# A change to a kernel

A Trainium2 kernel in raw Bass for eight cores. Each change is traced through the code before it is run; then its result is given, and at the end why.

## The inputs

From the reference program:

~~~python
D_MODEL = 1024
BATCH = 8
SEQ = 4096
DEPTH = 1
HEAD_DIM = 64
DIL_GROUPS = ((128, 1), (512, 4), (2048, 16))
DIL_HEADS = 4
DIL_WIDTH = len(DIL_GROUPS) * DIL_HEADS * HEAD_DIM
DIL_OUT = DIL_HEADS * HEAD_DIM
SWA_Q_HEADS = 16
SWA_KV_HEADS = 2
SWA_REP = SWA_Q_HEADS // SWA_KV_HEADS
SWA_WINDOW = 128
SWA_Q_WIDTH = SWA_Q_HEADS * HEAD_DIM
SWA_KV_WIDTH = SWA_KV_HEADS * HEAD_DIM
N_ALIBI_HEADS = SWA_Q_HEADS + len(DIL_GROUPS) * DIL_HEADS
ATTN_BLOCK = 128
SPLIT_SIZES = (DIL_WIDTH, DIL_WIDTH, DIL_WIDTH, SWA_Q_WIDTH, SWA_KV_WIDTH, SWA_KV_WIDTH, D_MODEL, D_MODEL)
SPLIT_POINTS = tuple(sum(SPLIT_SIZES[:i + 1]) for i in range(len(SPLIT_SIZES) - 1))
IN_COLS = sum(SPLIT_SIZES)
N_EXPERTS = 32
TOP_K = 4
D_FF = 1024
SWIGLU_LIMIT = 7.0
SWIGLU_ALPHA = 1.702
MOE_BLOCK = 128
LN_EPS = 1e-5
DEEPNORM_ALPHA = (2 * DEPTH) ** 0.25
DEEPNORM_BETA = (8 * DEPTH) ** -0.25
NEG_INF = -1e30
def setup_inputs(seed: int = 0) -> dict:
    key = jax.random.key(seed)
    ks = jax.random.split(key, 20)
    f32 = jnp.float32
    beta = DEEPNORM_BETA
    col_scale = jnp.concatenate([
        jnp.ones((2 * DIL_WIDTH,), f32), jnp.full((DIL_WIDTH,), beta, f32),
        jnp.ones((SWA_Q_WIDTH + SWA_KV_WIDTH,), f32), jnp.full((SWA_KV_WIDTH,), beta, f32),
        jnp.ones((2 * D_MODEL,), f32)])
    nrm = lambda k, shape: jax.random.normal(k, shape, f32)
    return {
        "x": nrm(ks[0], (BATCH, SEQ, D_MODEL)),
        "w_in": nrm(ks[1], (DEPTH, D_MODEL, IN_COLS)) * (D_MODEL ** -0.5) * col_scale,
        "sinks": 0.5 * nrm(ks[2], (DEPTH, SWA_Q_HEADS)),
        "w_proj_a": nrm(ks[3], (DEPTH, DIL_OUT, D_MODEL)) * (DIL_OUT ** -0.5),
        "w_proj_b": nrm(ks[4], (DEPTH, SWA_Q_WIDTH, D_MODEL)) * (SWA_Q_WIDTH ** -0.5),
        "w_out": nrm(ks[5], (DEPTH, D_MODEL, D_MODEL)) * (D_MODEL ** -0.5) * beta,
        "ln1_g": 1.0 + 0.05 * nrm(ks[6], (DEPTH, D_MODEL)),
        "ln1_b": 0.02 * nrm(ks[7], (DEPTH, D_MODEL)),
        "router_w": nrm(ks[8], (DEPTH, D_MODEL, N_EXPERTS)) * (D_MODEL ** -0.5),
        "router_b": 0.01 * nrm(ks[9], (DEPTH, N_EXPERTS)),
        "w_gate": nrm(ks[10], (DEPTH, N_EXPERTS, D_MODEL, D_FF)) * (D_MODEL ** -0.5),
        "b_gate": 0.02 * nrm(ks[11], (DEPTH, N_EXPERTS, D_FF)),
        "w_up": nrm(ks[12], (DEPTH, N_EXPERTS, D_MODEL, D_FF)) * (D_MODEL ** -0.5),
        "b_up": 0.02 * nrm(ks[13], (DEPTH, N_EXPERTS, D_FF)),
        "w_down": nrm(ks[14], (DEPTH, N_EXPERTS, D_FF, D_MODEL)) * (D_FF ** -0.5) * beta,
        "b_down": 0.02 * nrm(ks[15], (DEPTH, N_EXPERTS, D_MODEL)),
        "ln2_g": 1.0 + 0.05 * nrm(ks[16], (DEPTH, D_MODEL)),
        "ln2_b": 0.02 * nrm(ks[17], (DEPTH, D_MODEL)),
    }
~~~

## The kernel

This version passes the check below. Parts that the changes do not touch are left out, as marked.

~~~python
import numpy as np
from contextlib import ExitStack
import concourse.bass as bass
import concourse.mybir as mybir
from concourse.bass_utils import run_bass_kernel_spmd
F32 = mybir.dt.float32
BF16 = mybir.dt.bfloat16
I32 = mybir.dt.int32
U32 = mybir.dt.uint32
AF = mybir.ActivationFunctionType
ALU = mybir.AluOpType
AX = mybir.AxisListType
S = 4096
D = 1024
NT = S // 128
NCORES = 8
ALPHA = 2.0 ** 0.25
LN_EPS = 1e-5
NEG = -1.0e30
NE = 32
CAP = 640
NB = CAP // 128
SG = CAP // 2
NSLOT = NE * CAP
# ... lines 25 to 28 left out
DIL = [1, 1, 4, 16]
def host_consts():
    ident = np.eye(128, dtype=np.float32)
# ... lines 32 to 34 left out
    for m, (maxd, scale) in enumerate(MASKS):
# ... lines 36 to 45 left out
def acc_count(bu):
    na = 0
# ... lines 48 to 50 left out
class Own:
    def __init__(self, sem):
        self.sem, self.n = sem, 0
    def mark(self, inst):
        inst.then_inc(self.sem, 1)
        self.n += 1
def build():
# ... lines 58 to 60 left out
    ident_d = nc.dram_tensor("ident", [128, 128], F32, kind="ExternalInput").ap()
# ... lines 62 to 66 left out
    wpa_d = nc.dram_tensor("w_proj_a", [256, D], F32, kind="ExternalInput").ap()
    wpb_d = nc.dram_tensor("w_proj_b", [D, D], F32, kind="ExternalInput").ap()
    wo_d = nc.dram_tensor("w_out", [D, D], F32, kind="ExternalInput").ap()
    lnp_d = nc.dram_tensor("lnp", [128, 4 * D], F32, kind="ExternalInput").ap()
    rw_d = nc.dram_tensor("router_w", [D, 32], F32, kind="ExternalInput").ap()
    rb_d = nc.dram_tensor("rb", [128, 32], F32, kind="ExternalInput").ap()
    cst_d = nc.dram_tensor("cst", [128, 320], F32, kind="ExternalInput").ap()
    wgate_d = nc.dram_tensor("w_gate", [32, D, D], F32, kind="ExternalInput").ap()
    wup_d = nc.dram_tensor("w_up", [32, D, D], F32, kind="ExternalInput").ap()
    wdown_d = nc.dram_tensor("w_down", [32, D, D], F32, kind="ExternalInput").ap()
    bgu_d = nc.dram_tensor("bgu", [128, 512], F32, kind="ExternalInput").ap()
# ... lines 78 to 84 stand in the diff
            return st.enter_context(nc.sbuf_tensor("sb_" + name, shape, dt))
        def ps(name, shape, dt, st=es):
            return st.enter_context(nc.psum_tensor("ps_" + name, shape, dt))
        def sem(name):
            return es.enter_context(nc.semaphore(name))
# ... lines 90 to 93 left out
        ident = sb("ident", [128, 128], F32)
        identb = sb("identb", [128, 128], BF16)
# ... lines 96 to 98 left out
        idx_all = sb("idx_all", [128, NT * 4], I32)
        gate_all = sb("gate_all", [128, NT * 4], F32)
        cst = sb("cst", [128, 320], F32)
        utri, ones_f, iota_e, ebase = cst[:, 0:128], cst[:, 128:256], cst[:, 256:288], cst[:, 288:320]
        pX = ExitStack()
        xT = sb("xT", [128, 8, S], BF16, pX)
        v_own = Own(sem("v_own"))
# ... lines 106 to 113 left out
        def sp_0(e):
            e.dma_start(out=ident[:], in_=ident_d).then_inc(d_ident, 16)
# ... lines 116 to 150 left out
        with ExitStack() as p1:
            QT = [sb("QT%d" % i, [128, S], BF16, p1) for i in range(2)]
# ... lines 153 to 177 left out
        def pool_1(e):
# ... lines 179 to 183 left out
            for ji, (g, p) in enumerate(JOBS):
                par = ji % 2
# ... lines 186 to 199 left out
        def pe_1(e):
# ... lines 201 to 227 left out
            for ji, (g, p) in enumerate(JOBS):
                par, r, n0 = ji % 2, DIL[g], first_group(ji)
# ... lines 230 to 279 left out
        def evac_to(n):
# ... lines 281 to 289 left out
            dst = QT[ji % 2] if k < 8 else KTd
# ... lines 291 to 295 left out
        def act_1(e):
            for ji, (g, p) in enumerate(JOBS):
                r = DIL[g]
                nbs = NT // r
                for n in range(0 if ji == 0 else first_group(ji), first_group(ji) + (8 if g == 0 else 24), 2):
                    e.wait_ge(s1_pj, n + 1)
                    dst, src = evac_to(n)
# ... lines 303 to 322 left out
        def dve_1(e):
            for ji, (g, p) in enumerate(JOBS):
# ... lines 325 to 327 left out
                for n in range(1 if ji == 0 else first_group(ji) + 1, first_group(ji) + (8 if g == 0 else 24), 2):
                    e.wait_ge(s1_pj, n + 1)
                    dst, src = evac_to(n)
# ... lines 331 to 333 left out
                for qb in range(NT + 1):
# ... lines 335 to 345 left out
                    if qb >= 1 and (qb - 1) % 2 == 1 and g != 1:
                        bu = (32 * ji + qb - 1) // 2
                        e.wait_ge(s1_pv, 2 * bu + 2)
                        if g == 0:
                            b4, half = (bu % 16) // 2, bu % 2
                            si, hs = b4 % 2, slice(half * 256, half * 256 + 256)
# ... lines 352 to 395 left out
        with ExitStack() as p2:
            wg = sb("wg", [128, 8, 2048], BF16, p2)
# ... lines 398 to 405 left out
            sg = sb("sg", [128, 2048], F32, p2)
# ... lines 407 to 413 left out
            stats = sb("stats", [128, 12], F32, p2)
            mv = sb("mv", [128, 8], F32, p2)
            lg = sb("lg", [128, 32], F32, p2)
            top8 = sb("top8", [128, 8], F32, p2)
            idx8 = sb("idx8", [128, 8], U32, p2)
            idxf = sb("idxf", [128, 8], F32, p2)
            negmax = sb("negmax", [128, 1], F32, p2)
            e4 = sb("e4", [128, 4], F32, p2)
            s4 = sb("s4", [128, 2], F32, p2)
            mask = sb("mask", [128, 32], F32, p2)
# ... lines 424 to 431 stand in the diff
        F, CT, CL = B[0:5], B[5:7], B[7]
        d_c2, d_w2, d_x2 = sem("d_c2"), sem("d_w2"), sem("d_x2")
        d_oT = [sem("d_oT%d" % i) for i in range(2)]
# ... lines 435 to 437 left out
        s2_rt, s2_lg, s2_ps = sem("s2_rt"), sem("s2_lg"), sem("s2_pos")
        s2_sg, s2_mTa, s2_yTa, s2_sq, s2_na, s2_yb, s2_e4 = (sem("s2_" + n) for n in
                                                           ("sg", "mTa", "yTa", "sqrt", "na", "ybf", "e4"))
# ... lines 441 to 447 stand in the diff
                            in_=w_in_v[:, :, C_GA + n4 * 512:C_GA + (n4 + 1) * 512]).then_inc(d_w2, 16)
            e.dma_start(out=wpa[:], in_=wpa_d.rearrange("(c p) d -> p c d", p=128)).then_inc(d_w2, 16)
            for hf in range(2):
                hs = slice(hf * 512, (hf + 1) * 512)
                e.dma_start(out=wpb[:, :, hs], in_=wpb_d.rearrange("(c p) d -> p c d", p=128)[:, :, hs]).then_inc(d_w2, 16)
                e.dma_start(out=wo[:, :, hs], in_=wo_d.rearrange("(c p) d -> p c d", p=128)[:, :, hs]).then_inc(d_w2, 16)
        def sp_2w(e):
            e.dma_start(out=cst[:], in_=cst_d).then_inc(d_c2, 16)
            e.dma_start(out=rw[:], in_=rw_d.rearrange("(dc p) e -> p dc e", p=128)).then_inc(d_c2, 16)
            e.dma_start(out=rb[:], in_=rb_d).then_inc(d_c2, 16)
            e.dma_start(out=ln1[:].rearrange("p a d -> p (a d)"), in_=lnp_d[:, 0:2048]).then_inc(d_c2, 16)
        def weights_2(e):
# ... lines 460 to 466 stand in the diff
                        e.wait_ge(s2_p, 4 * (a - 1))
                    e.dma_start(out=oTt[a % 2][:], in_=oT_d[:, :, ts].rearrange("c p t -> p c t")).then_inc(d_oT[a % 2], 16)
# ... lines 469 to 480 stand in the diff
                    n4 = half * 2 + n2
                    if half == 0 and n2 == 0:
                        if a >= 1:
                            e.wait_ge(s2_mTv, a)
                    elif half == 0:
# ... lines 486 to 489 left out
                    for dc in range(8):
# ... lines 491 to 493 left out
            def proj(a, which):
                nck, w_, c0 = (2, wpa, 8) if which == 0 else (8, wpb, 0)
                for hf in range(2):
# ... lines 497 to 500 left out
                    else:
                        e.wait_ge(s2_m, 4 * a + 1 + hf)
# ... lines 503 to 506 left out
            def tail(a):
                for hf in range(2):
                    e.wait_ge(s2_m1, 2 * a + 1 + hf)
# ... lines 510 to 514 left out
                    for c4 in range(4):
                        c = hf * 4 + c4
                        m = e.transpose(out=F[(4, 0)[hf]][:, c4 * 128:(c4 + 1) * 128], in_=m1[:, c * 128:(c + 1) * 128],
                                        identity=ident[:])
# ... lines 519 to 521 left out
                for hf in range(2):
                    e.wait_ge(s2_m, 4 * a + 3 + hf)
# ... lines 524 to 527 left out
            def router_tr(c):
                e.wait_ge(s2_y, c + 1)
# ... lines 530 to 532 left out
                for hf in range(2):
                    for c4 in range(4):
                        k = hf * 4 + c4
                        m = e.transpose(out=CT[hf][:, c4 * 128:(c4 + 1) * 128], in_=y32s[c % 2][:, k * 128:(k + 1) * 128],
                                        identity=ident[:])
                    m.then_inc(s2_rt, 1)
            def logits(c):
                e.wait_ge(s2_yTa, c + 1)
                e.wait_ge(s2_yTv, c + 1)
                if c >= 1:
                    e.wait_ge(s2_clr, c)
                for dc in range(8):
                    m = e.matmul(out=CL[:, 0:32], lhsT=yT[:, dc, :], rhs=rw[:, dc, :], start=(dc == 0), stop=(dc == 7))
                m.then_inc(s2_lg, 1)
# ... lines 547 to 553 stand in the diff
                if a < NT:
                    gates(a, 0)
                    proj(a, 0)
# ... lines 557 to 561 left out
                    logits(c)
                if a < NT:
                    proj(a, 1)
# ... lines 565 to 570 stand in the diff
                a, b, c = s_, s_ - 1, s_ - 2
                if 0 <= b < NT:
                    e.wait_ge(s2_var, b + 1)
                    e.activation(out=mv[:, 2:3], in_=mv[:, 2:3], func=AF.Sqrt).then_inc(s2_sq, 1)
                if a < NT:
                    for n4 in range(2):
# ... lines 577 to 579 left out
                        e.activation(out=sg[:, n4 * 512:(n4 + 1) * 512], in_=F[n4][:], func=AF.Sigmoid).then_inc(s2_sg, 1)
                if c >= 0:
                    e.wait_ge(s2_rt, 2 * c + 1)
                    e.copy(out=yT[:, 0:4, :], in_=CT[0][:].rearrange("p (c t) -> p c t", c=4)).then_inc(s2_yTa, 1)
                if 0 <= b < NT:
                    e.wait_ge(s2_mv, b + 1)
                    e.wait_ge(s2_m1, 2 * b + 2)
                    e.activation(out=m2[:], in_=zts[b % 2][:], func=AF.Identity, scale=mv[:, 3:4],
                                 bias=mv[:, 4:5]).then_inc(s2_na, 1)
                    e.wait_ge(s2_y, b + 1)
                    if b >= 2:
                        e.wait_ge(d_xs2[b % 2], 64 * (b // 2))
                    e.copy(out=ybf[b % 2][:], in_=y32s[b % 2][:]).then_inc(s2_yb, 1)
                if a < NT:
                    for n4 in range(2, 4):
# ... lines 595 to 597 left out
                        e.activation(out=sg[:, n4 * 512:(n4 + 1) * 512], in_=F[n4 - 2][:], func=AF.Sigmoid).then_inc(s2_sg, 1)
                if c >= 0:
                    e.wait_ge(s2_top, c + 1)
                    e.activation(out=e4[:], in_=top8[:, 0:4], func=AF.Exp, bias=negmax[:, 0:1], scale=1.0,
                                 accum_out=s4[:, 0:1]).then_inc(s2_e4, 1)
# ... lines 603 to 605 left out
        def dve_2(e):
            def own(inst):
                v_own.mark(inst)
                e.wait_ge(v_own.sem, v_own.n)
            def ln_stats(b):
# ... lines 611 to 617 left out
                e.tensor_scalar(out=mv[:, 2:3], in0=mv[:, 1:2], scalar1=LN_EPS, scalar2=None, op0=ALU.add).then_inc(s2_var, 1)
                e.wait_ge(s2_sq, b + 1)
                own(e.reciprocal(out=mv[:, 3:4], in_=mv[:, 2:3]))
                e.scalar_tensor_tensor(out=mv[:, 4:5], in0=mv[:, 0:1], scalar=-1.0, in1=mv[:, 3:4],
                                       op0=ALU.mult, op1=ALU.mult).then_inc(s2_mv, 1)
            def gated(a, which):
                for hf in range(2):
                    hs = slice(hf * 512, (hf + 1) * 512)
                    e.wait_ge(s2_p, 4 * a + 2 * which + hf + 1)
                    e.wait_ge(s2_sg, 4 * a + 2 * which + hf + 1)
                    if which == 0:
                        if a >= 1:
                            e.wait_ge(s2_tr, 2 * a)
                        e.tensor_tensor(out=m1[:, hs], in0=F[2 + hf][:], in1=sg[:, hs], op=ALU.mult).then_inc(s2_m, 1)
                    else:
                        if a >= 1:
                            e.wait_ge(s2_y, a)
                        e.tensor_tensor(out=m2[:, hs], in0=F[2 + hf][:], in1=sg[:, 1024 + hf * 512:1536 + hf * 512],
                                        op=ALU.mult).then_inc(s2_m, 1)
            def choose(c):
                e.wait_ge(s2_lg, c + 1)
                own(e.tensor_tensor(out=lg[:], in0=CL[:, 0:32], in1=rb[:], op=ALU.add))
                own(e.max(out=top8[:], in_=lg[:]))
                own(e.max_index(out=idx8[:], in_max=top8[:], in_values=lg[:]))
                e.tensor_copy(out=idxf[:], in_=idx8[:])
                e.tensor_scalar(out=negmax[:], in0=top8[:, 0:1], scalar1=-1.0, scalar2=None, op0=ALU.mult).then_inc(s2_top, 1)
                e.tensor_scalar(out=mask[:], in0=lg[:], scalar1=top8[:, 3:4], scalar2=None, op0=ALU.is_ge).then_inc(s2_mask, 1)
# ... lines 645 to 665 stand in the diff
                a, b, c = s_, s_ - 1, s_ - 2
                if 0 <= b < NT:
                    ln_stats(b)
# ... lines 669 to 671 left out
                if 0 <= b < NT:
                    e.wait_ge(s2_na, b + 1)
                    e.tensor_tensor(out=m2[:], in0=m2[:], in1=ln1[:, 0, :], op=ALU.mult).then_inc(s2_gam, 1)
# ... lines 675 to 678 left out
                if a < NT:
# ... lines 680 to 683 left out
                    for hf in range(2):
                        hs = slice(hf * 512, (hf + 1) * 512)
                        e.wait_ge(s2_o, 2 * a + hf + 1)
                        if a >= 2:
                            e.wait_ge(s2_na, a - 1)
                        e.scalar_tensor_tensor(out=zts[a % 2][:, hs], in0=xres[:, hs], scalar=float(ALPHA), in1=F[2 + hf][:],
# ... lines 690 to 695 stand in the diff
            e.reg_mov(bc, NSLOT - 1)
            for s_ in range(NT + 2):
                a, b, c = s_, s_ - 1, s_ - 2
                if 0 <= b < NT:
                    e.wait_ge(s2_gam, b + 1)
                    if b >= 2:
                        e.wait_ge(d_y32[b % 2], 16 * (b // 2))
                        e.wait_ge(s2_rt, 2 * (b - 1))
                        e.wait_ge(s2_yb, b - 1)
                    e.tensor_tensor(out=y32s[b % 2][:], in0=m2[:], in1=ln1[:, 1, :], op=ALU.add).then_inc(s2_y, 1)
                if a < NT:
                    for hf in range(2):
                        hs = slice(hf * 512, (hf + 1) * 512)
                        e.wait_ge(s2_m, 4 * a + 3 + hf)
                        e.tensor_tensor(out=m1[:, hs], in0=m1[:, hs], in1=m2[:, hs], op=ALU.add).then_inc(s2_m1, 1)
                if c >= 0:
                    e.wait_ge(s2_idx, c + 1)
                    e.wait_ge(s2_yb, c + 1)
                    for k in range(4):
# ... lines 715 to 734 stand in the diff
            ysb = [sb("ysb%d" % i, [128, D], BF16, p4) for i in range(2)]
            pT = [ps("pT%d" % i, [128, 1024], BF16, p4) for i in range(2)]
# ... lines 737 to 778 stand in the diff
                par = e_ % 2
                e.wait_ge(s3_Te, (e_ + 1) * NB)
                e.wait_ge(d_wg[par], 32 * (e_ // 2 + 1))
                for n in range(16):
                    sgi, fc = n // 8, n % 8
                    ss, q = slice(sgi * SG, (sgi + 1) * SG), e_ * 16 + n
                    if q >= 2:
                        e.wait_ge(s3_gt, q - 1)
                    for dc in range(8):
                        m = e.matmul(out=pG[n % 2][:, 0:SG], lhsT=wgt[par][:, dc, fc * 128:(fc + 1) * 128],
                                     rhs=xsT[par][:, dc, ss], start=(dc == 0), stop=(dc == 7))
                    m.then_inc(s3_G, 1)
                    if n == 0:
                        e.wait_ge(d_wu[par], 32 * (e_ // 2 + 1))
                    if q >= 2:
                        e.wait_ge(s3_ub, q - 1)
                    for dc in range(8):
                        m = e.matmul(out=pU[n % 2][:, 0:SG], lhsT=wup[par][:, dc, fc * 128:(fc + 1) * 128],
                                     rhs=xsT[par][:, dc, ss], start=(dc == 0), stop=(dc == 7))
                    m.then_inc(s3_U, 1)
                if e_ + 1 < NE:
# ... lines 800 to 816 stand in the diff
                    n = e_ * NB + blk
                    e.wait_ge(s3_T, n + 1)
                    if e_ >= 2 and blk == 0:
# ... lines 820 to 857 stand in the diff
                    if n < 16:
                        col = e_ * 8 + n % 8
                        e.wait_ge(s3_G, q + 1)
                        if q >= 2:
# ... lines 862 to 990 stand in the diff
            pe_1(e)
            barrier(e, 2)
            pe_2(e)
# ... lines 994 to 999 stand in the diff
            act_1(e)
            barrier(e, 2)
# ... lines 1002 to 1016 left out
        def gpsimd(e):
            barrier(e, 1)
# ... lines 1019 to 1029 stand in the diff
            sp_1(e)
            barrier(e, 2)
            sp_2w(e)
# ... lines 1033 to 1045 left out
def kernel(**inputs):
# ... lines 1047 to 1051 left out
    ident, negd = host_consts()
# ... lines 1053 to 1059 left out
    bgu = np.concatenate([f("b_gate").reshape(32, 8, 128).transpose(2, 0, 1).reshape(128, 256),
# ... lines 1061 to 1078 left out
~~~

## The check

Each version is built for the chip and then run in the instruction-level simulator with its race detector on. The run must end, and the outputs must be finite and agree with the reference within bounds. A version can fail by a data race, a semaphore race, a deadlock, NaN or inf, wrong values, a read of memory that it has not written, or a refusal by the build. The simulator fills memory that was never written with NaN and refuses most reads of bytes that still belong to an earlier tile. The race detector takes semaphore waits and drains, with what follows from them, as order. Queue order serves between TensorE's matmuls and transposes, except in the row-tile case below; on another engine it does not order a compute instruction's write after an earlier compute instruction's read, whatever the distance. It also counts as data races, when nothing orders them, two engines on one PSUM bank and 32-partition quadrant, reads included; two matmuls from different row tiles of one tiling mode into one bank and quadrant; and two Pool instructions in which different Q7 cores both read or both write the same 16 partitions, the cores being counted from each operand's start partition. A wait on an engine's compute instruction covers its earlier compute instructions. Most reads of SBUF or PSUM bytes last written under another tensor's name are refused, padding included.

## Change 1, to the kernel above

~~~diff
--- before.py
+++ after.py
@@ -78,7 +78,9 @@
     bdn_d = nc.dram_tensor("b_down", [32, D], F32, kind="ExternalInput").ap()
     y32_d = nc.dram_tensor("y32_scratch", [S, D], F32, kind="ExternalOutput").ap()
     xs_d = nc.dram_tensor("xs_scratch", [NSLOT, D], BF16, kind="ExternalOutput").ap()
-    ys_d = nc.dram_tensor("ys_scratch", [NSLOT, D], BF16, kind="ExternalOutput").ap()
+    ys_d = nc.dram_tensor("ys_scratch", [NSLOT + 128, D], BF16, kind="ExternalOutput").ap()
+    gs_d = nc.dram_tensor("gs_scratch", [NSLOT, 1], F32, kind="ExternalOutput").ap()
+    gT_d = nc.dram_tensor("gT_scratch", [32, S], F32, kind="ExternalOutput").ap()
     es = ExitStack()
     with es:
         def sb(name, shape, dt, st=es):
@@ -424,8 +426,10 @@
             slotf = sb("slotf", [128, 32], F32, p2)
             ovf = sb("ovf", [128, 32], F32, p2)
             CNT = sb("CNT", [128, 32], F32, p2)
-            oh = sb("oh", [128, 32], F32, p2)
-            j32 = sb("j32", [128, 32], F32, p2)
+            oh4 = sb("oh4", [128, 4, 32], F32, p2)
+            j4 = sb("j4", [128, 4, 32], F32, p2)
+            gd = sb("gd", [128, 32], F32, p2)
+            gts = [sb("gts%d" % i, [32, 128], F32, p2) for i in range(2)]
             slotk = sb("slotk", [128, 4], F32, p2)
             okk = sb("okk", [128, 4], F32, p2)
             B = [ps("B%d" % i, [128, 512], F32, p2) for i in range(8)]
@@ -441,7 +445,9 @@
         s2_m, s2_mTv, s2_z, s2_var, s2_mv, s2_gam, s2_yTv = (sem("s2_" + n) for n in
                                                             ("m", "mTv", "z", "var", "mv", "gam", "yTv"))
         s2_top, s2_mask, s2_clr, s2_idx = sem("s2_top"), sem("s2_mask"), sem("s2_clr"), sem("s2_idx")
-        s2_m1, s2_y = sem("s2_m1"), sem("s2_y")
+        s2_m1, s2_y, s2_gd = sem("s2_m1"), sem("s2_y"), sem("s2_gd")
+        d_gs2, s2_gts = sem("d_gs2"), sem("s2_gts")
+        d_gts = [sem("d_gts%d" % i) for i in range(2)]
         def pool_2w(e):
             for n4 in range(4):
                 e.dma_start(out=wg[:, :, n4 * 512:(n4 + 1) * 512],
@@ -460,7 +466,10 @@
             e.wait_ge(d_w2, 16 * 9)
             e.wait_ge(d_c2, 16 * 4)
         def sp_2(e):
-            for a in range(NT + 1):
+            for a in range(NT + 3):
+                if a >= 3:
+                    e.wait_ge(s2_gts, a - 2)
+                    e.dma_start(out=gT_d[:, (a - 3) * 128:(a - 2) * 128], in_=gts[(a - 3) % 2][:]).then_inc(d_gts[(a - 3) % 2], 16)
                 if a < NT:
                     ts = slice(a * 128, (a + 1) * 128)
                     if a >= 2:
@@ -469,12 +478,13 @@
                     if a >= 1:
                         e.wait_ge(s2_z, 2 * a)
                     e.dma_start(out=xres[:], in_=x[ts, :]).then_inc(d_x2, 16)
-                if a >= 1:
+                if 1 <= a <= NT:
                     b = a - 1
                     e.wait_ge(s2_y, b + 1)
                     e.dma_start(out=y32_d[b * 128:(b + 1) * 128, :], in_=y32s[b % 2][:]).then_inc(d_y32[b % 2], 16)
             for i in range(2):
                 e.wait_ge(d_y32[i], 16 * 16)
+                e.wait_ge(d_gts[i], 16 * 16)
         def pe_2(e):
             def gates(a, half):
                 for n2 in range(2):
@@ -547,7 +557,11 @@
             def pos(c):
                 e.wait_ge(s2_mask, c + 1)
                 e.matmul(out=CL[:, 32:64], lhsT=utri, rhs=mask[:], start=True, stop=True)
-                e.matmul(out=CL[:, 64:96], lhsT=ones_f, rhs=mask[:], start=True, stop=True).then_inc(s2_ps, 1)
+                m = e.matmul(out=CL[:, 64:96], lhsT=ones_f, rhs=mask[:], start=True, stop=True)
+                if c >= 1:
+                    e.wait_ge(s2_gd, c)
+                    m = e.transpose(out=CL[0:32, 96:224], in_=gd[:], identity=ident[:])
+                m.then_inc(s2_ps, 1)
             weights_2(e)
             for s_ in range(NT + 2):
                 a, c = s_, s_ - 2
@@ -565,6 +579,9 @@
                     tail(a)
                 if c >= 0:
                     pos(c)
+            e.wait_ge(s2_clr, NT)
+            e.wait_ge(s2_gd, NT)
+            e.transpose(out=CL[0:32, 96:224], in_=gd[:], identity=ident[:]).then_inc(s2_ps, 1)
         def act_2(e):
             weights_2(e)
             for s_ in range(NT + 2):
@@ -645,21 +662,31 @@
             def place(c):
                 e.wait_ge(s2_ps, c + 1)
                 e.wait_ge(s2_e4, c + 1)
-                own(e.reciprocal(out=s4[:, 1:2], in_=s4[:, 0:1]))
+                e.reciprocal(out=s4[:, 1:2], in_=s4[:, 0:1])
+                if c >= 1:
+                    if c >= 3:
+                        e.wait_ge(d_gts[(c - 1) % 2], 16 * ((c - 1) // 2))
+                    e.tensor_copy(out=gts[(c - 1) % 2][:], in_=CL[0:32, 96:224]).then_inc(s2_gts, 1)
                 own(e.tensor_tensor(out=slotf[:], in0=CL[:, 32:64], in1=CNT[:], op=ALU.add))
                 e.tensor_tensor(out=CNT[:], in0=CL[:, 64:96], in1=CNT[:], op=ALU.add).then_inc(s2_clr, 1)
                 own(e.tensor_scalar(out=ovf[:], in0=slotf[:], scalar1=float(CAP), scalar2=1.0e6,
                                     op0=ALU.is_ge, op1=ALU.mult))
                 own(e.tensor_tensor(out=slotf[:], in0=slotf[:], in1=ebase, op=ALU.add))
                 own(e.tensor_tensor(out=slotf[:], in0=slotf[:], in1=ovf[:], op=ALU.add))
-                for k in range(4):
-                    own(e.tensor_scalar(out=oh[:], in0=iota_e, scalar1=idxf[:, k:k + 1], scalar2=None, op0=ALU.is_equal))
-                    own(e.tensor_tensor(out=j32[:], in0=oh[:], in1=slotf[:], op=ALU.mult))
-                    own(e.reduce_sum(out=slotk[:, k:k + 1], in_=j32[:], axis=AX.X))
-                own(e.tensor_scalar(out=okk[:], in0=slotk[:], scalar1=float(NSLOT), scalar2=None, op0=ALU.is_lt))
+                own(e.tensor_tensor(out=oh4[:], in0=iota_e.unsqueeze(1).to_broadcast([128, 4, 32]),
+                                    in1=idxf[:, 0:4].unsqueeze(2).to_broadcast([128, 4, 32]), op=ALU.is_equal))
+                own(e.tensor_tensor(out=j4[:], in0=oh4[:], in1=slotf[:].unsqueeze(1).to_broadcast([128, 4, 32]), op=ALU.mult))
+                own(e.reduce_sum(out=slotk[:], in_=j4[:], axis=AX.X))
+                e.tensor_scalar(out=okk[:], in0=slotk[:], scalar1=float(NSLOT), scalar2=None, op0=ALU.is_lt)
                 own(e.tensor_scalar(out=e4[:], in0=e4[:], scalar1=s4[:, 1:2], scalar2=None, op0=ALU.mult))
                 own(e.tensor_tensor(out=gate_all[:, c * 4:(c + 1) * 4], in0=e4[:], in1=okk[:], op=ALU.mult))
-                e.tensor_copy(out=idx_all[:, c * 4:(c + 1) * 4], in_=slotk[:]).then_inc(s2_idx, 1)
+                e.tensor_scalar(out=idx_all[:, c * 4:(c + 1) * 4], in0=slotk[:], scalar1=float(NSLOT), scalar2=None,
+                                op0=ALU.min).then_inc(s2_idx, 1)
+                own(e.tensor_tensor(out=j4[:], in0=oh4[:],
+                                    in1=gate_all[:, c * 4:(c + 1) * 4].unsqueeze(2).to_broadcast([128, 4, 32]), op=ALU.mult))
+                if c >= 1:
+                    e.wait_ge(s2_ps, c + 1)
+                e.reduce_sum(out=gd[:], in_=j4[:].rearrange("p k x -> p x k"), axis=AX.X).then_inc(s2_gd, 1)
             own(e.memset(CNT[:], 0.0))
             weights_2(e)
             for s_ in range(NT + 2):
@@ -690,6 +717,9 @@
                                                op0=ALU.mult, op1=ALU.add).then_inc(s2_z, 1)
                 if c >= 0:
                     place(c)
+            e.wait_ge(s2_ps, NT + 1)
+            e.wait_ge(d_gts[1], 16 * (NT // 2 - 1))
+            e.tensor_copy(out=gts[1][:], in_=CL[0:32, 96:224]).then_inc(s2_gts, 1)
         def pool_2(e):
             weights_2(e)
             bc = e.alloc_register("bc")
@@ -715,20 +745,25 @@
                         e.indirect_dma_start(
                             out=xs_d[:, :], out_offset=bass.IndirectOffsetOnAxis(ap=idx_all[:, c * 4 + k:c * 4 + k + 1], axis=0),
                             in_=ybf[c % 2][:, :], in_offset=None, bounds_check=bc, oob_is_err=False).then_inc(d_xs2[c % 2], 16)
+                    for k in range(4):
+                        e.indirect_dma_start(
+                            out=gs_d[:, :], out_offset=bass.IndirectOffsetOnAxis(ap=idx_all[:, c * 4 + k:c * 4 + k + 1], axis=0),
+                            in_=gate_all[:, c * 4 + k:c * 4 + k + 1], in_offset=None, bounds_check=bc,
+                            oob_is_err=False).then_inc(d_gs2, 16)
             for i in range(2):
                 e.wait_ge(d_xs2[i], 64 * 16)
-            return bc
+            e.wait_ge(d_gs2, 64 * NT)
         pX.close()
         with ExitStack() as p4:
             wgt = [sb("wgt%d" % i, [128, 8, D], BF16, p4) for i in range(2)]
             wup = [sb("wup%d" % i, [128, 8, D], BF16, p4) for i in range(2)]
             wdn = [sb("wdn%d" % i, [128, 8, D], BF16, p4) for i in range(2)]
-            bdr = [sb("bdr%d" % i, [1, D], BF16, p4) for i in range(2)]
             bgu = sb("bgu", [128, 512], F32, p4)
-            onesr = sb("onesr", [1, 128], BF16, p4)
-            xs = [sb("xs%d" % i, [128, D], BF16, p4) for i in range(2)]
+            zrow = sb("zrow", [128, D], BF16, p4)
+            xs = [sb("xs%d" % i, [128, NB, D], BF16, p4) for i in range(2)]
+            gsl = [sb("gsl%d" % i, [128, NB], F32, p4) for i in range(2)]
             xsT = [sb("xsT%d" % i, [128, 8, CAP], BF16, p4) for i in range(2)]
-            hT = [sb("hT%d" % i, [128, 8, CAP], BF16, p4) for i in range(2)]
+            hT = sb("hT", [128, 8, CAP], BF16, p4)
             gtt = [sb("gtt%d" % i, [128, SG], F32, p4) for i in range(2)]
             sgm = [sb("sgm%d" % i, [128, SG], F32, p4) for i in range(2)]
             ubt = [sb("ubt%d" % i, [128, SG], F32, p4) for i in range(2)]
@@ -737,42 +772,48 @@
             pG = [ps("pG%d" % i, [128, 512], F32, p4) for i in range(2)]
             pU = [ps("pU%d" % i, [128, 512], F32, p4) for i in range(2)]
             pY = [ps("pY%d" % i, [128, 512], F32, p4) for i in range(2)]
-        d_bgu = sem("d_bgu")
-        d_wg, d_wu, d_wd, d_bd = ([sem("d_%s%d" % (n, i)) for i in range(2)] for n in ("wg", "wu", "wd", "bd"))
+        d_bgu, d_zrow = sem("d_bgu"), sem("d_zrow")
+        d_wg, d_wu, d_wd = ([sem("d_%s%d" % (n, i)) for i in range(2)] for n in ("wg", "wu", "wd"))
         d_xs = [sem("d_xs%d" % i) for i in range(2)]
+        d_gsl = [sem("d_gsl%d" % i) for i in range(2)]
         d_ys = [sem("d_ys%d" % i) for i in range(2)]
         s3_T, s3_Te, s3_G, s3_U, s3_Y = sem("s3_T"), sem("s3_Te"), sem("s3_G"), sem("s3_U"), sem("s3_Y")
-        s3_gt, s3_sg, s3_ub, s3_cl, s3_gs, s3_h = (sem("s3_" + n) for n in ("gt", "sg", "ub", "cl", "gs", "h"))
-        s3_ya, s3_yv = sem("s3_ya"), sem("s3_yv")
+        s3_gt, s3_sg, s3_ub, s3_gs, s3_h = (sem("s3_" + n) for n in ("gt", "sg", "ub", "gs", "h"))
+        s3_ya, s3_zr = sem("s3_ya"), sem("s3_zr")
         def sp_3(e):
             e.dma_start(out=bgu[:], in_=bgu_d).then_inc(d_bgu, 16)
             def rows_in(e_):
-                for blk in range(NB):
-                    n = e_ * NB + blk
-                    if n >= 2:
-                        e.wait_ge(s3_T, n - 1)
-                    e.dma_start(out=xs[n % 2][:], in_=xs_d[n * 128:(n + 1) * 128, :]).then_inc(d_xs[n % 2], 16)
+                r0 = e_ * CAP
+                if e_ >= 2:
+                    e.wait_ge(s3_T, (e_ - 1) * NB)
+                e.dma_start(out=xs[e_ % 2][:], in_=xs_d[r0:r0 + CAP, :].rearrange("(n p) d -> p n d", p=128)).then_inc(d_xs[e_ % 2], 16)
+                if e_ >= 2:
+                    e.wait_ge(s3_ya, 2 * (e_ - 1) * NB)
+                e.dma_start(out=gsl[e_ % 2][:], in_=gs_d[r0:r0 + CAP, :].rearrange("(n p) o -> p (n o)", p=128),
+                            allow_slow_non_contiguous=True).then_inc(d_gsl[e_ % 2], 16)
             rows_in(0)
+            e.wait_ge(s3_zr, 1)
+            e.dma_start(out=ys_d[NSLOT:NSLOT + 128, :], in_=zrow[:]).then_inc(d_zrow, 16)
             for e_ in range(NE):
                 if e_ + 1 < NE:
                     rows_in(e_ + 1)
                 for blk in range(NB):
                     n = e_ * NB + blk
-                    e.wait_ge(s3_ya, n + 1)
-                    e.wait_ge(s3_yv, n + 1)
+                    e.wait_ge(s3_ya, 2 * n + 2)
                     e.dma_start(out=ys_d[n * 128:(n + 1) * 128, :], in_=ysb[n % 2][:]).then_inc(d_ys[n % 2], 16)
             for i in range(2):
                 e.wait_ge(d_ys[i], 16 * (NE * NB // 2))
+            e.wait_ge(d_zrow, 16)
         def pe_3(e):
             def turn(e_):
+                e.wait_ge(d_xs[e_ % 2], 16 * (e_ // 2 + 1))
                 for blk in range(NB):
                     n = e_ * NB + blk
-                    e.wait_ge(d_xs[n % 2], 16 * (n // 2 + 1))
                     if n >= 2:
                         e.wait_ge(s3_Te, n - 1)
                     for dc in range(8):
-                        m = e.transpose(out=pT[n % 2][:, dc * 128:(dc + 1) * 128], in_=xs[n % 2][:, dc * 128:(dc + 1) * 128],
-                                        identity=identb[:])
+                        m = e.transpose(out=pT[n % 2][:, dc * 128:(dc + 1) * 128],
+                                        in_=xs[e_ % 2][:, blk, dc * 128:(dc + 1) * 128], identity=identb[:])
                     m.then_inc(s3_T, 1)
             turn(0)
             for e_ in range(NE):
@@ -800,17 +841,15 @@
                     turn(e_ + 1)
                 e.wait_ge(s3_h, (e_ + 1) * 16)
                 e.wait_ge(d_wd[par], 32 * (e_ // 2 + 1))
-                e.wait_ge(d_bd[par], 16 * (e_ // 2 + 1))
                 for blk in range(NB):
                     n = e_ * NB + blk
                     for hf in range(2):
                         if n >= 1:
-                            e.wait_ge(s3_ya if hf == 0 else s3_yv, n)
+                            e.wait_ge(s3_ya, 2 * n - 1 + hf)
                         for fc in range(8):
-                            e.matmul(out=pY[hf][:], lhsT=hT[par][:, fc, blk * 128:(blk + 1) * 128],
-                                     rhs=wdn[par][:, fc, hf * 512:(hf + 1) * 512], start=(fc == 0), stop=False)
-                        e.matmul(out=pY[hf][:], lhsT=onesr[0:1, :], rhs=bdr[par][0:1, hf * 512:(hf + 1) * 512],
-                                 start=False, stop=True).then_inc(s3_Y, 1)
+                            m = e.matmul(out=pY[hf][:], lhsT=hT[:, fc, blk * 128:(blk + 1) * 128],
+                                         rhs=wdn[par][:, fc, hf * 512:(hf + 1) * 512], start=(fc == 0), stop=(fc == 7))
+                        m.then_inc(s3_Y, 1)
         def act_3(e):
             def turned(e_):
                 for blk in range(NB):
@@ -820,38 +859,38 @@
                         e.wait_ge(s3_U, (e_ - 1) * 16)
                     e.copy(out=xsT[e_ % 2][:, :, blk * 128:(blk + 1) * 128],
                            in_=pT[n % 2][:].rearrange("p (c t) -> p c t", c=8)).then_inc(s3_Te, 1)
-            e.wait_ge(d_bgu, 16)
             turned(0)
             for e_ in range(NE):
                 for n in range(16):
-                    q, col = e_ * 16 + n, e_ * 8 + n % 8
+                    q = e_ * 16 + n
                     e.wait_ge(s3_gt, q + 1)
                     if q >= 2:
                         e.wait_ge(s3_gs, q - 1)
                     e.activation(out=sgm[n % 2][:], in_=gtt[n % 2][:], func=AF.Sigmoid, scale=1.702).then_inc(s3_sg, 1)
-                    e.wait_ge(s3_U, q + 1)
-                    if q >= 2:
-                        e.wait_ge(s3_h, q - 1)
-                    e.activation(out=ubt[n % 2][:], in_=pU[n % 2][:, 0:SG], func=AF.Identity,
-                                 bias=bgu[:, 256 + col:256 + col + 1], scale=1.0).then_inc(s3_ub, 1)
                 if e_ + 1 < NE:
                     turned(e_ + 1)
+                e.wait_ge(d_gsl[e_ % 2], 16 * (e_ // 2 + 1))
                 for blk in range(NB):
                     n = e_ * NB + blk
-                    e.wait_ge(s3_Y, 2 * n + 1)
                     if n >= 2:
                         e.wait_ge(d_ys[n % 2], 16 * (n // 2))
-                    e.copy(out=ysb[n % 2][:, 0:512], in_=pY[0][:]).then_inc(s3_ya, 1)
+                    for hf in range(2):
+                        e.wait_ge(s3_Y, 2 * n + 1 + hf)
+                        e.activation(out=ysb[n % 2][:, hf * 512:(hf + 1) * 512], in_=pY[hf][:], func=AF.Copy,
+                                     scale=gsl[e_ % 2][:, blk:blk + 1]).then_inc(s3_ya, 1)
         def dve_3(e):
-            v_own.mark(e.memset(onesr[:], 1.0))
-            e.wait_ge(d_bgu, 16)
             def product(q):
                 n = q % 16
                 sgi, fc = n // 8, n % 8
-                e.wait_ge(s3_cl, q + 1)
                 e.wait_ge(s3_gs, q + 1)
-                e.scalar_tensor_tensor(out=hT[q // 16 % 2][:, fc, sgi * SG:(sgi + 1) * SG], in0=ubt[q % 2][:], scalar=1.0,
-                                       in1=gtt[q % 2][:], op0=ALU.add, op1=ALU.mult).then_inc(s3_h, 1)
+                if q >= 16 and n == 0:
+                    e.wait_ge(s3_Y, (q // 16) * NB * 2)
+                e.scalar_tensor_tensor(out=hT[:, fc, sgi * SG:(sgi + 1) * SG], in0=ubt[q % 2][:], scalar=-6.0,
+                                       in1=gtt[q % 2][:], op0=ALU.max, op1=ALU.mult).then_inc(s3_h, 1)
+            e.memset(zrow[:], 0.0).then_inc(s3_zr, 1)
+            e.wait_ge(d_bgu, 16)
+            v_own.mark(e.tensor_scalar(out=bgu[:, 256:512], in0=bgu[:, 256:512], scalar1=1.0, scalar2=None, op0=ALU.add))
+            e.wait_ge(v_own.sem, v_own.n)
             for e_ in range(NE):
                 for n in range(17):
                     q = e_ * 16 + n
@@ -862,129 +901,123 @@
                             e.wait_ge(s3_h, q - 1)
                         e.tensor_scalar(out=gtt[n % 2][:], in0=pG[n % 2][:, 0:SG], scalar1=bgu[:, col:col + 1], scalar2=7.0,
                                         op0=ALU.add, op1=ALU.min).then_inc(s3_gt, 1)
+                        e.wait_ge(s3_U, q + 1)
+                        e.tensor_scalar(out=ubt[n % 2][:], in0=pU[n % 2][:, 0:SG], scalar1=bgu[:, 256 + col:257 + col],
+                                        scalar2=8.0, op0=ALU.add, op1=ALU.min).then_inc(s3_ub, 1)
                     if n >= 1:
                         product(q - 1)
-                for blk in range(NB):
-                    n = e_ * NB + blk
-                    e.wait_ge(s3_Y, 2 * n + 2)
-                    if n >= 2:
-                        e.wait_ge(d_ys[n % 2], 16 * (n // 2))
-                    e.tensor_copy(out=ysb[n % 2][:, 512:1024], in_=pY[1][:]).then_inc(s3_yv, 1)
         def pool_3(e):
-            def load_expert(e_):
-                par = e_ % 2
-                if e_ >= 2:
-                    e.wait_ge(s3_Y, (e_ - 1) * NB * 2)
-                for dst, src, d in ((wgt, wgate_d, d_wg), (wup, wup_d, d_wu), (wdn, wdown_d, d_wd)):
-                    for hf in range(2):
-                        hs = slice(hf * 512, (hf + 1) * 512)
-                        e.dma_start(out=dst[par][:, :, hs],
-                                    in_=src[e_].rearrange("(dc p) f -> p dc f", p=128)[:, :, hs]).then_inc(d[par], 16)
-                e.dma_start(out=bdr[par][:], in_=bdn_d[e_:e_ + 1, :]).then_inc(d_bd[par], 16)
-            load_expert(0)
+            def load(e_, dst, src, d):
+                for hf in range(2):
+                    e.dma_start(out=dst[e_ % 2][:, hf * 4:(hf + 1) * 4, :],
+                                in_=src[e_].rearrange("(dc p) f -> p dc f", p=128)[:, hf * 4:(hf + 1) * 4, :]).then_inc(d[e_ % 2], 16)
+            for e_ in range(2):
+                load(e_, wgt, wgate_d, d_wg)
+                load(e_, wup, wup_d, d_wu)
+                load(e_, wdn, wdown_d, d_wd)
             for e_ in range(NE):
-                if e_ + 1 < NE:
-                    load_expert(e_ + 1)
                 for n in range(16):
                     q = e_ * 16 + n
-                    e.wait_ge(s3_ub, q + 1)
-                    e.tensor_scalar(out=ubt[n % 2][:], in0=ubt[n % 2][:], scalar1=7.0, scalar2=-7.0,
-                                    op0=ALU.min, op1=ALU.max).then_inc(s3_cl, 1)
                     e.wait_ge(s3_sg, q + 1)
                     e.tensor_tensor(out=gtt[n % 2][:], in0=gtt[n % 2][:], in1=sgm[n % 2][:], op=ALU.mult).then_inc(s3_gs, 1)
+                    if n == 2 and 1 <= e_ < NE - 1:
+                        e.wait_ge(s3_Y, e_ * NB * 2)
+                        load(e_ + 1, wdn, wdown_d, d_wd)
+                if e_ + 2 < NE:
+                    e.wait_ge(s3_U, (e_ + 1) * 16)
+                    load(e_ + 2, wgt, wgate_d, d_wg)
+                    load(e_ + 2, wup, wup_d, d_wu)
         with ExitStack() as p5:
             ln2 = sb("ln2", [128, 2, 1024], F32, p5)
-            G = [[sb("G%d_%d" % (k, i), [128, D], BF16, p5) for i in range(2)] for k in range(4)]
-            yr = [sb("yr%d" % i, [128, D], F32, p5) for i in range(2)]
-            acc = sb("acc5", [128, D], F32, p5)
-            z2 = sb("z2", [128, D], F32, p5)
+            bdn = sb("bdn", [32, D], F32, p5)
+            gT = sb("gT", [32, S], F32, p5)
+            G = [sb("G%d" % i, [128, 4, D], BF16, p5) for i in range(3)]
+            yr = [sb("yr%d" % i, [128, D], F32, p5) for i in range(3)]
+            z2 = [sb("z2_%d" % i, [128, D], F32, p5) for i in range(2)]
             tn = sb("tn", [128, D], F32, p5)
             ot = [sb("ot%d" % i, [128, D], F32, p5) for i in range(2)]
             stats2 = sb("stats2", [128, 12], F32, p5)
-            mv2 = sb("mv2", [128, 8], F32, p5)
-        d_ln2 = sem("d_ln2")
-        d_yr = [sem("d_yr%d" % i) for i in range(2)]
-        d_G = [[sem("d_G%d_%d" % (k, i)) for i in range(2)] for k in range(4)]
+            mv2 = [sb("mv2_%d" % i, [128, 4], F32, p5) for i in range(2)]
+            pZ = [ps("pZ%d" % i, [128, 1024], F32, p5) for i in range(2)]
+        d_ln2, d_bdn = sem("d_ln2"), sem("d_bdn")
+        d_yr = [sem("d_yr%d" % i) for i in range(3)]
+        d_G = [sem("d_G%d" % i) for i in range(3)]
         d_out = [sem("d_out%d" % i) for i in range(2)]
-        s4_zero, s4_acc, s4_z, s4_var, s4_sq, s4_mv, s4_na, s4_gam, s4_o = (
-            sem("s4_" + n) for n in ("zero", "acc", "z", "var", "sqrt", "mv", "na", "gam", "o"))
+        s4_sum, s4_z, s4_var, s4_sq, s4_o = (sem("s4_" + n) for n in ("sum", "z", "var", "sqrt", "o"))
         def sp_4(e):
             e.dma_start(out=ln2[:].rearrange("p a d -> p (a d)"), in_=lnp_d[:, 2048:4096]).then_inc(d_ln2, 16)
-            for i in range(NT + 1):
+            e.dma_start(out=bdn[:], in_=bdn_d).then_inc(d_bdn, 16)
+            e.dma_start(out=gT[:], in_=gT_d).then_inc(d_bdn, 16)
+            for i in range(NT + 2):
                 if i < NT:
-                    if i >= 2:
-                        e.wait_ge(s4_z, i - 1)
-                    e.dma_start(out=yr[i % 2][:], in_=y32_d[i * 128:(i + 1) * 128, :]).then_inc(d_yr[i % 2], 16)
-                if i >= 1:
-                    j = i - 1
+                    if i >= 3:
+                        e.wait_ge(s4_z, i - 2)
+                    e.dma_start(out=yr[i % 3][:], in_=y32_d[i * 128:(i + 1) * 128, :]).then_inc(d_yr[i % 3], 16)
+                if i >= 2:
+                    j = i - 2
                     e.wait_ge(s4_o, j + 1)
                     e.dma_start(out=out[j * 128:(j + 1) * 128, :], in_=ot[j % 2][:]).then_inc(d_out[j % 2], 16)
             for i in range(2):
                 e.wait_ge(d_out[i], 16 * 16)
-        def pool_4(e, bc):
-            for k in range(4):
-                for i in range(2):
-                    m = e.memset(G[k][i][:], 0.0)
-            m.then_inc(s4_zero, 1)
-            e.wait_ge(s4_zero, 1)
-            e.wait_ge(d_ln2, 16)
-            for i in range(NT + 1):
-                if i < NT:
-                    if i >= 2:
-                        e.wait_ge(s4_acc, i - 1)
+        def pool_4(e):
+            bz = e.alloc_register("bz")
+            e.reg_mov(bz, NSLOT)
+            for i in range(NT):
+                if i >= 3:
+                    e.wait_ge(s4_sum, i - 2)
+                for k in range(4):
+                    e.indirect_dma_start(
+                        out=G[i % 3][:, k, :], out_offset=None, in_=ys_d[:, :],
+                        in_offset=bass.IndirectOffsetOnAxis(ap=idx_all[:, i * 4 + k:i * 4 + k + 1], axis=0),
+                        bounds_check=bz, oob_is_err=False).then_inc(d_G[i % 3], 16)
+        def pe_4(e):
+            e.wait_ge(d_bdn, 32)
+            for i in range(NT):
+                if i >= 2:
+                    e.wait_ge(s4_z, i - 1)
+                for hf in range(2):
+                    e.matmul(out=pZ[i % 2][:, hf * 512:(hf + 1) * 512], lhsT=gT[:, i * 128:(i + 1) * 128],
+                             rhs=bdn[:, hf * 512:(hf + 1) * 512], start=True, stop=False)
+                    if hf == 0:
+                        e.wait_ge(d_G[i % 3], 64 * (i // 3 + 1))
                     for k in range(4):
-                        e.indirect_dma_start(
-                            out=G[k][i % 2][:, :], out_offset=None, in_=ys_d[:, :],
-                            in_offset=bass.IndirectOffsetOnAxis(ap=idx_all[:, i * 4 + k:i * 4 + k + 1], axis=0),
-                            bounds_check=bc, oob_is_err=False).then_inc(d_G[k][i % 2], 16)
-                if i >= 1:
-                    j = i - 1
-                    e.wait_ge(s4_gam, j + 1)
-                    if j >= 2:
-                        e.wait_ge(d_out[j % 2], 16 * (j // 2))
-                    e.tensor_tensor(out=ot[j % 2][:], in0=tn[:], in1=ln2[:, 1, :], op=ALU.add).then_inc(s4_o, 1)
+                        m = e.matmul(out=pZ[i % 2][:, hf * 512:(hf + 1) * 512], lhsT=identb[:],
+                                     rhs=G[i % 3][:, k, hf * 512:(hf + 1) * 512], start=False, stop=(k == 3))
+                m.then_inc(s4_sum, 1)
         def dve_4(e):
             def own(inst):
                 v_own.mark(inst)
                 e.wait_ge(v_own.sem, v_own.n)
+            def finish(i):
+                mv = mv2[i % 2]
+                e.wait_ge(s4_sq, i + 1)
+                e.reciprocal(out=mv[:, 2:3], in_=mv[:, 3:4])
+                own(e.scalar_tensor_tensor(out=tn[:], in0=z2[i % 2][:], scalar=mv[:, 0:1], in1=ln2[:, 0, :],
+                                           op0=ALU.subtract, op1=ALU.mult))
+                if i >= 2:
+                    e.wait_ge(d_out[i % 2], 16 * (i // 2))
+                e.scalar_tensor_tensor(out=ot[i % 2][:], in0=tn[:], scalar=mv[:, 2:3], in1=ln2[:, 1, :],
+                                       op0=ALU.mult, op1=ALU.add).then_inc(s4_o, 1)
             e.wait_ge(d_ln2, 16)
             for i in range(NT):
-                for k in range(4):
-                    e.wait_ge(d_G[k][i % 2], 16 * (i // 2 + 1))
-                    g = gate_all[:, i * 4 + k:i * 4 + k + 1]
-                    if k == 0:
-                        own(e.tensor_scalar(out=acc[:], in0=G[0][i % 2][:], scalar1=g, scalar2=None, op0=ALU.mult))
-                    elif k < 3:
-                        own(e.scalar_tensor_tensor(out=acc[:], in0=G[k][i % 2][:], scalar=g, in1=acc[:],
-                                                   op0=ALU.mult, op1=ALU.add))
-                    else:
-                        e.scalar_tensor_tensor(out=acc[:], in0=G[k][i % 2][:], scalar=g, in1=acc[:],
-                                               op0=ALU.mult, op1=ALU.add).then_inc(s4_acc, 1)
-                e.wait_ge(s4_acc, i + 1)
-                e.wait_ge(d_yr[i % 2], 16 * (i // 2 + 1))
-                if i >= 1:
-                    e.wait_ge(s4_na, i)
-                e.scalar_tensor_tensor(out=z2[:], in0=yr[i % 2][:], scalar=float(ALPHA), in1=acc[:],
+                mv = mv2[i % 2]
+                e.wait_ge(s4_sum, i + 1)
+                e.wait_ge(d_yr[i % 3], 16 * (i // 3 + 1))
+                e.scalar_tensor_tensor(out=z2[i % 2][:], in0=yr[i % 3][:], scalar=float(ALPHA), in1=pZ[i % 2][:],
                                        op0=ALU.mult, op1=ALU.add).then_inc(s4_z, 1)
                 e.wait_ge(s4_z, i + 1)
-                e.bn_stats(out=stats2[:, 0:6], in_=z2[:, 0:512])
-                own(e.bn_stats(out=stats2[:, 6:12], in_=z2[:, 512:1024]))
-                own(e.bn_aggr(out=mv2[:, 0:2], in_=stats2[:, 0:12]))
-                e.tensor_scalar(out=mv2[:, 2:3], in0=mv2[:, 1:2], scalar1=LN_EPS, scalar2=None, op0=ALU.add).then_inc(s4_var, 1)
-                e.wait_ge(s4_sq, i + 1)
-                own(e.reciprocal(out=mv2[:, 3:4], in_=mv2[:, 2:3]))
-                e.scalar_tensor_tensor(out=mv2[:, 4:5], in0=mv2[:, 0:1], scalar=-1.0, in1=mv2[:, 3:4],
-                                       op0=ALU.mult, op1=ALU.mult).then_inc(s4_mv, 1)
-                e.wait_ge(s4_na, i + 1)
-                e.tensor_tensor(out=tn[:], in0=tn[:], in1=ln2[:, 0, :], op=ALU.mult).then_inc(s4_gam, 1)
+                e.bn_stats(out=stats2[:, 0:6], in_=z2[i % 2][:, 0:512])
+                own(e.bn_stats(out=stats2[:, 6:12], in_=z2[i % 2][:, 512:1024]))
+                own(e.bn_aggr(out=mv[:, 0:2], in_=stats2[:, 0:12]))
+                e.tensor_scalar(out=mv[:, 2:3], in0=mv[:, 1:2], scalar1=LN_EPS, scalar2=None, op0=ALU.add).then_inc(s4_var, 1)
+                if i >= 1:
+                    finish(i - 1)
+            finish(NT - 1)
         def act_4(e):
             for i in range(NT):
+                mv = mv2[i % 2]
                 e.wait_ge(s4_var, i + 1)
-                e.activation(out=mv2[:, 2:3], in_=mv2[:, 2:3], func=AF.Sqrt).then_inc(s4_sq, 1)
-                e.wait_ge(s4_mv, i + 1)
-                if i >= 1:
-                    e.wait_ge(s4_o, i)
-                e.activation(out=tn[:], in_=z2[:], func=AF.Identity, scale=mv2[:, 3:4], bias=mv2[:, 4:5]).then_inc(s4_na, 1)
+                e.activation(out=mv[:, 3:4], in_=mv[:, 2:3], func=AF.Sqrt).then_inc(s4_sq, 1)
         def tensor(e):
             pe_0(e)
             barrier(e, 1)
@@ -994,6 +1027,7 @@
             barrier(e, 3)
             pe_3(e)
             barrier(e, 4)
+            pe_4(e)
         def scalar(e):
             act_0(e)
             barrier(e, 1)
@@ -1019,11 +1053,11 @@
             pool_1(e)
             barrier(e, 2)
             pool_2w(e)
-            bc = pool_2(e)
+            pool_2(e)
             barrier(e, 3)
             pool_3(e)
             barrier(e, 4)
-            pool_4(e, bc)
+            pool_4(e)
         def sync(e):
             sp_0(e)
             barrier(e, 1)
~~~

### Trace

1. The diff, hunk by hunk.
- DRAM: `ys_d` gains 128 rows; `gs_d` [20480,1] and `gT_d` [32,4096] are new.
- Phase 2 SBUF: `oh`/`j32` become `oh4`/`j4` [128,4,32]; `gd` and `gts[2]` are new.
- Semaphores: `s2_gd`, `s2_gts`, `d_gs2`, `d_gts[2]` are new.
- `sp_2`: the loop runs NT+3 trips, with a wait and a store of `gts` at the top of the body.
- `pos`: a transpose of `gd` into `CL[0:32, 96:224]`, plus one more after the loop.
- `place`: a copy of that region to `gts`, one-hot work for four choices at once, the index clamped to NSLOT, and a write of `gd`.
- `pool_2`: four scatters of gates.
- Phase 3: whole-expert `xs`, one `hT`, no bias matmul, clamps on VectorE, gates applied by ScalarE, new load order.
- Phase 4: gather into `G[3]`, sum on TensorE in `pZ`, LayerNorm on VectorE with `finish` one tile late.
- Engine bodies: `pe_4` called, `bc` no longer returned.

2. Space. Phase 4 of the storage (`p4`) holds six weight tiles of 16 KiB (96), `xs` 20, `xsT` 20, `hT` 10, `ysb` 4, six 1.25 KiB tiles (7.5), and `bgu` and `zrow` at 2 each: about 162 KiB, plus a few KiB that persist. The Trainium skill's SBUF page gives about 208 KiB usable. `p5` is about 84 KiB. Phase 2 grows by under 2 KiB and its total cannot be formed, since many tiles are left out. `pZ` takes four banks, and each matmul writes 512 fp32, one bank.

3. The PSUM bank `CL`. Can the new transpose meet a VectorE read, or wipe a sum? `pos(c)` starts after `e.wait_ge(s2_mask, c + 1)`, which follows the read in `choose(c)`. The increment `m.then_inc(s2_ps, 1)` sits on the transpose for c >= 1, so `place(c)` reads afterwards. `logits(c)` waits `s2_clr` c, marked after the `gts` copy of `place(c-1)`. Clearing bits does not clear data, and the eight-matmul logits group is complete before `pos`. The bank is safe.

4. `gd`, `j4`, `oh4` on VectorE. `gd` is rewritten in `place(c)` after `s2_ps >= c + 1`, which covers the transpose of the old value. `j4` is rewritten only after several `own` waits that cover the earlier `reduce_sum`. The unwaited `reciprocal` and `okk` are covered by the later `own` calls before their results are read. Nothing found there.

5. Counts on `gts`. Index j = c-1. Trip c=3, j=2: waits `d_gts[0] >= 16*1`, one store done. The final one, j=31: waits `d_gts[1] >= 16*15 = 240`, and 15 earlier odd indices (1 to 29) exist. `s2_gts` reaches 31 from `place(1..31)` and 32 from the tail. The sync queue stores j = a-3 for a = 3..34, 32 stores. The totals agree.

6. The same counts in time. When is `s2_gts >= 1` met, and what stands behind the wait that asks for it? In `dve_2`, `a, b, c = s_, s_ - 1, s_ - 2`, and `place(c)` is the last thing in a step. `place(0)` makes no increment because of `if c >= 1`. The first increment is therefore in `place(1)`, at step s_=3. In general `place(a-2)` is at the end of step s_=a.

7. `sp_2` by hand.
- a=0,1,2: the loads of `oTt` and `xres` for tiles 0, 1, 2 and the `y32` stores for 0 and 1. The last wait here is `s2_y >= 2`, met by Pool's `b = 1` in its step 2.
- a=3: the body begins with `e.wait_ge(s2_gts, a - 2)`, that is `s2_gts >= 1`. Only behind it come `e.dma_start(out=oTt[a % 2][:], in_=oT_d[:, :, ts]...)` and `e.dma_start(out=xres[:], in_=x[ts, :])` for tile 3. The queue's waits sit on the issuing sequencer, so nothing later in this stream issues.

8. Does step 3 need tile 3's loads before `place(1)`? In `dve_2` step 3, the block `if a < NT:` produces `zts[a % 2]` from `xres[:, hs]` and increments `s2_z`; `place(c)` follows it. That block waits `e.wait_ge(s2_o, 2 * a + hf + 1)`, so `s2_o >= 7`, from `tail(3)` on TensorE. `tail(3)` needs `s2_m1` for tile 3, which needs `s2_m`, which needs `s2_p >= 13` and on, from `proj(3, ...)`. `proj(3, ...)` uses the two-deep `oTt`, and tile 3's bytes are loaded only by the blocked trip. The wait on `d_oT` in `proj` and the one on `d_x2` before `xres` is read are in left-out lines. The semaphores have per-tile increments, and both tiles are refilled in place, so a passing kernel has to take these waits; without them the reads would be unordered against the DMAs.

9. The TensorE side. In `pe_2` step 3, `proj(3, 0)`, `proj(3, 1)` and `tail(3)` all precede `pos(1)`. `place(1)` begins with `e.wait_ge(s2_ps, c + 1)`, so `s2_ps >= 2`, from `pos(1)`. The circle is thus closed twice: sync waits for `place(1)`; `place(1)` waits for `pos(1)`, behind `proj(3)`, which waits for `oTt` of tile 3 behind the sync wait; and VectorE itself stands at tile 3's `xres` before `place(1)`.

10. Could another queue supply those loads, or could the sync stream run a trip ahead? `oTt` and `xres` are loaded only in the printed `sp_2` trips, each with `ts = slice(a * 128, (a + 1) * 128)`, so trip a loads tile a and no more. The older `s2_y` wait is harmless since it stands behind the loads of its own trip and asks for work that Pool does early in step a. The new wait stands in front of the loads and asks for the end of step a. No schedule avoids it, since the streams are in program order.

11. Remaining places, briefly. `gs_d` rows of unfilled slots are read in phase 3 as `xs_d` rows already were; both are output tensors, and the initial contents are not stated. Gathers of index 20480 read the zero row, stored by sync and waited with `d_zrow`. `hT` single: `product` waits `s3_Y` at `(q // 16) * 10` before the first write of an expert, covering the previous expert's down matmuls. `ubt` is clamped at 8 above and -6 below after a bias of +1, equal to the old clamp plus 1. `tn` in `finish` is rewritten after later `own` waits. `bdn` and `gT` are loaded under `d_bdn >= 32`.

12. Weighing. The possible doubts of step 11 lie in phases after phase 2, which the run should never reach. The cycle at sync trip a=3 is certain on every schedule: sync, TensorE and VectorE should stop in phase 2, step 3, with `s2_gts` at 0. The forecast is a deadlock.

Verdict before the run: it deadlocks (chance of passing: 3 in 100).

### Result

The version deadlocked.

~~~text
DeadlockException: Deadlock detected!
simulate(): machine quiescent with 5 timeline(s) still parked — deadlock:
  Core 0: PE waits for SP, SP waits for DVE, DVE waits for PE.
  Core 0: PE is stuck at I-10397 (EventSemaphore, just before kernel.py:514): d_oT1 (Sem134) is 16 and must be >= 32. SP I-47604 (DMACopy, kernel.py:477) would add 16, but comes 3 instructions after I-47601, where SP is stuck; 14 more instructions would add to it.
  Core 0: SP is stuck at I-47601 (EventSemaphore, just before kernel.py:472): s2_gts (Sem168) is 0 and must be >= 1. DVE I-38714 (TensorCopy, kernel.py:669) would add 1, but comes 42 instructions after I-38672, where DVE is stuck; 31 more instructions would add to it.
  Core 0: DVE is stuck at I-38672 (EventSemaphore, just before kernel.py:698): s2_rt (Sem143) is 2 and must be >= 4. PE I-10411 (Matmult, kernel.py:546) would add 1, but comes 14 instructions after I-10397, where PE is stuck; 61 more instructions would add to it.
  Core 0: ACT is stuck at I-30772 (EventSemaphore, just before kernel.py:600): s2_rt (Sem143) is 2 and must be >= 3. PE I-10411 (Matmult, kernel.py:546) would add 1, but comes 14 instructions after I-10397, where PE is stuck; 61 more instructions would add to it.
  Core 0: PL is stuck at I-45333 (EventSemaphore, just after kernel.py:749): s2_gam (Sem158) is 2 and must be >= 3. DVE I-38675 (TensorTensor, kernel.py:701) would add 1, but comes 3 instructions after I-38672, where DVE is stuck; 29 more instructions would add to it.
~~~

## Trying a fix

Steps 7 to 10 found it: SP's `s2_gts >= 1` (0) precedes tile 3's load, `d_oT1` 16 of 32; PE stops there, DVE at `s2_rt` 2 of 4. The store must follow its trip's loads. Separately, `product` lost `s3_cl`, leaving its `ubt` read unwaited; `s3_ub` supplies it.

~~~diff
--- before.py
+++ after.py
@@ -468,7 +468,4 @@
         def sp_2(e):
             for a in range(NT + 3):
-                if a >= 3:
-                    e.wait_ge(s2_gts, a - 2)
-                    e.dma_start(out=gT_d[:, (a - 3) * 128:(a - 2) * 128], in_=gts[(a - 3) % 2][:]).then_inc(d_gts[(a - 3) % 2], 16)
                 if a < NT:
                     ts = slice(a * 128, (a + 1) * 128)
@@ -483,4 +480,7 @@
                     e.wait_ge(s2_y, b + 1)
                     e.dma_start(out=y32_d[b * 128:(b + 1) * 128, :], in_=y32s[b % 2][:]).then_inc(d_y32[b % 2], 16)
+                if a >= 3:
+                    e.wait_ge(s2_gts, a - 2)
+                    e.dma_start(out=gT_d[:, (a - 3) * 128:(a - 2) * 128], in_=gts[(a - 3) % 2][:]).then_inc(d_gts[(a - 3) % 2], 16)
             for i in range(2):
                 e.wait_ge(d_y32[i], 16 * 16)
@@ -884,4 +884,5 @@
                 sgi, fc = n // 8, n % 8
                 e.wait_ge(s3_gs, q + 1)
+                e.wait_ge(s3_ub, q + 1)
                 if q >= 16 and n == 0:
                     e.wait_ge(s3_Y, (q // 16) * NB * 2)
~~~

Trip a now issues tile a's loads and the `y32` store before asking for `place(a - 2)`, and step a needs nothing of trip a + 1. The 32 stores and the `d_gts` counts are unchanged. The `s3_ub` wait asks only for an earlier VectorE instruction, so it cannot block. The main risk is a fault in phases 3 and 4, which have not run yet: unfilled rows or the new sum. A pass is likelier than not. Chance of passing: 77 in 100.

The patched version failed with a data race.

~~~text
RaceCondition: Single-core race (core 0)
WRITE(sb_tn) without proper synchronization with prior op READ(sb_tn) which is DVE instruction #4566, but this WRITE is only synchronized with DVE instructions through #4565.
Prior Instruction I-45745 : DVE TensorScalarPtr out=[dt.float32@sb_ot0_set:[[1024, 128], [1, 1024]]] in=[dt.float32@sb_tn_set:[[1024, 128], [1, 1024]], dt.float32@sb_mv2_0_set+2:[[4, 128], [1, 1]], dt.float32@sb_ln2_set+1024:[[2048, 128], [1, 1024]]] op0=AluOpType.mult reverse0=False op1=AluOpType.add reverse1=False apply_transpose=False is_tensor_scalar_addr=False is_scalar_tensor_tensor=True is_tensor_tensor_scan=False negate_second_output=False  update:S[s4_o]++1
[cut]
~~~

### A second try, on top of the first

The first fault is gone and another that it hid shows, in phase 4. The message, cut after the prior instruction, names a write of `tn` after the read by VectorE #4566, covered only through #4565. #4566 writes `ot0` with `mv2_0`, so its tile is even. Inside the loop, the `s4_z` wait of step i covers the previous `finish`. But `finish(NT - 1)`, which the change put after the loop, follows `finish(30)` at once: `s4_sq >= 32` rests on tile 31's `s4_var`, marked before `finish(30)`, and the `own` in `finish(30)` covers its `tn` write, #4565, not the later read. Queue order does not order that write after the read. `finish(i)` must wait for `s4_o >= i` before writing `tn`; placed inside `finish`, the wait makes every call safe.

~~~diff
--- before.py
+++ after.py
@@ -994,4 +994,6 @@
                 e.wait_ge(s4_sq, i + 1)
                 e.reciprocal(out=mv[:, 2:3], in_=mv[:, 3:4])
+                if i >= 1:
+                    e.wait_ge(s4_o, i)
                 own(e.scalar_tensor_tensor(out=tn[:], in0=z2[i % 2][:], scalar=mv[:, 0:1], in1=ln2[:, 0, :],
                                            op0=ALU.subtract, op1=ALU.mult))
~~~

Each `finish` adds one to `s4_o`, so `s4_o >= i` holds exactly when `finish(i - 1)` has completed, its read of `tn` included. That work stands earlier in the same queue, so no cycle arises. VectorE's accesses to its other tiles of phase 4, `z2`, `mv2`, `stats2` and `ot`, are covered by `own`, `s4_z`, `s4_sq` or `d_out`. What remains is the comparison of values, which the race may have kept from running. Chance of passing: 86 in 100.

The patched version passed the check.

The pass confirms both reported cures, but not the `s3_ub` wait, which no run tested alone. Without that wait the read of `ubt` was uncovered only at `n` = 0 and `n` = 15 of each expert: for the others, the `s3_h` wait ahead of the next `gtt` write covers a `product` that stands behind the `ubt` write in the VectorE queue. Further, the patched version was not run on a chip. The moved store cures the deadlock and adds an order that the kernel before the change did not have: tile a + 1's `oTt` load now stands behind `place(a - 2)` at the end of step a. The `s4_o` wait cures the race and adds order only for `finish(NT - 1)`. No further place to mend shows.

## Why change 1 failed

The rule comes from the code and the message: a wait holds everything behind it in its stream. The kernel before the change had the loads first in each `sp_2` trip. The skill's DMA page puts semaphore waits on the issuing sequencer, so a chip would hang too (not run).

The second rule, from the check's text: off TensorE, queue order does not order a compute instruction's write after an earlier compute instruction's read. Before the change, `act_4` waited for `s4_o` ahead of each write of `tn` after the first.

The trace in hindsight. Steps 6 to 9 decided it. Step 9 is false in "VectorE itself stands at tile 3's `xres`": it parked earlier, at its `s2_rt` wait. Step 11 is false for the last tile in "`tn` in `finish` is rewritten after later `own` waits": none stands between the last two calls of `finish`, and a run of the first patched version reported that race.

Step 8 rested on left-out waits; the result settles the one on `d_oT1`, but not the `d_x2` one. Step 11 looked at the clamps on `ubt` without asking what orders `product`'s read of it, which had rested on `s3_cl`. The trace named no second fault.

To carry over. When a store with a wait is added at the top of a trip of an in-order DMA queue, check that the increment it asks for can arrive without any instruction that stands behind that wait. For a reused tile, also check the call after the loop, where the waits of the loop body no longer intervene.
